# A change to a kernel

A Trainium2 kernel in raw Bass. Each change is traced through the code before it is run; then its result is given, and at the end why.

## The inputs

From the reference program:

~~~python
D_MODEL = 1024
BATCH = 1
SEQ = 256
DEPTH = 2
DEC_BATCH = 1
DEC_SEQ = 1024
PAST_LEN = 512
GRID_W = 64
DN_DK = 128
DN_DV = 128
DN_HEADS = (D_MODEL // 2) // DN_DV
DN_WIDTH = DN_HEADS * DN_DV
DN_CHUNK = 64
CONV_W = 3
SC_GROUPS = 4
SC_WIDTH = D_MODEL // 4
FO_GROUPS = 4
FO_GROUP_W = (D_MODEL // 4) // FO_GROUPS
FO_WIDTH = FO_GROUPS * FO_GROUP_W
D_MIX = DN_WIDTH + SC_WIDTH + FO_WIDTH
IN_SPLITS = (3 * DN_WIDTH, DN_WIDTH, DN_HEADS, DN_HEADS, DN_HEADS, DN_HEADS,
             SC_WIDTH, SC_WIDTH, SC_WIDTH, FO_WIDTH)
D_IN = sum(IN_SPLITS)
N_EXPERTS = 16
EC_CAPACITY = 2
D_EXPERT = 1024
N_MOD = 6
RMS_EPS = 1e-6
POS_BASE = 10000.0
kernel_name = 'hybrid_deltanet_conv_fourier_ec_diffusion_step'
_drawn_inputs = setup_inputs
def setup_inputs(seed: int = 0) -> dict:
    key = jax.random.key(seed)
    ks = jax.random.split(key, 24)
    f32 = jnp.float32
    nrm = lambda k, shape, s: jax.random.normal(k, shape, f32) * s
    dt = jnp.exp(jax.random.uniform(ks[11], (DEPTH, 2, DN_HEADS), f32,
                                    minval=math.log(1e-3), maxval=math.log(1e-1)))
    return {
        'x_prompt': nrm(ks[0], (BATCH, SEQ, D_MODEL), 1.0),
        'x_sample': nrm(ks[1], (DEC_BATCH, DEC_SEQ, D_MODEL), 1.0),
        'state_delta': nrm(ks[2], (DEC_BATCH, DEPTH, 2, DN_HEADS, DN_DK, DN_DV), DN_DK ** -0.5),
        'c': nrm(ks[3], (DEC_BATCH, D_MODEL), 1.0),
        'c_ctx': nrm(ks[4], (D_MODEL,), 1.0),
        'w_ada': nrm(ks[5], (DEPTH, D_MODEL, N_MOD * D_MODEL), 0.5 * D_MODEL ** -0.5),
        'b_ada': nrm(ks[6], (DEPTH, N_MOD * D_MODEL), 0.02),
        'norm1_w': 1.0 + nrm(ks[7], (DEPTH, D_MODEL), 0.02),
        'norm2_w': 1.0 + nrm(ks[8], (DEPTH, D_MODEL), 0.02),
        'w_in': nrm(ks[9], (DEPTH, D_MODEL, D_IN), D_MODEL ** -0.5),
        'dn_conv_w': nrm(ks[10], (DEPTH, CONV_W, 3 * DN_WIDTH), CONV_W ** -0.5),
        'dn_a_log': jnp.log(jax.random.uniform(ks[12], (DEPTH, 2, DN_HEADS), f32, minval=1.0, maxval=16.0)),
        'dn_dt_bias': jnp.log(jnp.expm1(dt)),
        'dn_norm_w': 1.0 + nrm(ks[13], (DEPTH, DN_DV), 0.02),
        'sc_conv_w': nrm(ks[14], (DEPTH, CONV_W, SC_WIDTH), CONV_W ** -0.5),
        'w_out': nrm(ks[15], (DEPTH, D_MIX, D_MODEL), D_MIX ** -0.5),
        'w_router': nrm(ks[16], (DEPTH, D_MODEL, N_EXPERTS), D_MODEL ** -0.5),
        'w_gate': nrm(ks[17], (DEPTH, N_EXPERTS, D_MODEL, D_EXPERT), D_MODEL ** -0.5),
        'w_up': nrm(ks[18], (DEPTH, N_EXPERTS, D_MODEL, D_EXPERT), D_MODEL ** -0.5),
        'w_down': nrm(ks[19], (DEPTH, N_EXPERTS, D_EXPERT, D_MODEL), D_EXPERT ** -0.5),
        'final_norm_w': 1.0 + nrm(ks[20], (D_MODEL,), 0.02),
    }
def setup_inputs(seed=0):
    import zlib
    import numpy as np
    out = dict(_drawn_inputs(seed))
    spreads = {}
    factors = {'state_delta': 5.7, 'norm2_w': 6.567, 'dn_norm_w': 8.0, 'final_norm_w': 2.945}
    for name, (base, spread) in spreads.items():
        noise = np.random.default_rng([zlib.crc32(name.encode()), seed]).standard_normal(out[name].shape)
        drawn = base * np.exp(spread * noise) if base else spread * noise
        out[name] = jnp.asarray(drawn.astype(out[name].dtype))
    for name, factor in factors.items():
        out[name] = (out[name] * factor).astype(out[name].dtype)
    return out
~~~

## The kernel

This version passes the check below. Parts that the changes do not touch are left out, as marked.

~~~python
from contextlib import ExitStack
import concourse.bass as bass
from concourse import mybir
F32 = mybir.dt.float32
BF16 = mybir.dt.bfloat16
U32 = mybir.dt.uint32
I32 = mybir.dt.int32
ALU = mybir.AluOpType
ACT = mybir.ActivationFunctionType
AX = mybir.AxisListType
ds = bass.ds
P = 128
D = 1024
KT = D // P
DEPTH = 2
LAT, CTX = 1024, 256
LT, CT = LAT // P, CTX // P
T = LT + CT
N = T * P
HEADS = 4
DNW = HEADS * P
SCW = FOW = 256
SC0 = 3 * DNW + DNW + 4 * HEADS
EXPERTS = 16
CAPL, CAPC = 2 * LAT // EXPERTS, 2 * CTX // EXPERTS
CAP = CAPL + CAPC
LEVELS = [1, 2, 4, 8, 16, 32, 64]
EPS = 1e-6
BANK = 512
R_ADA, R_N1, R_N2, R_DNC, R_SCC, R_DNN = 0, 48, 56, 64, 100, 106
ROWS = 107
SH1, SC1, G1, SH2, SC2, G2 = 0, 8, 16, 24, 32, 40
# ... lines 33 to 37 left out
def trunk(nc, x_prompt, x_sample, state_delta, c, c_ctx, w_ada, b_ada, norm1_w, norm2_w, w_in, dn_conv_w,
          dn_a_log, dn_dt_bias, dn_norm_w, sc_conv_w, w_out, w_router, w_gate, w_up, w_down, final_norm_w,
          consts, dft_lat, dft_ctx, pos_row, pos_col, y_prompt, y_sample, new_state):
    xres = nc.dram_tensor("xres", (N, D), F32, kind="Internal").ap()
    xnorm = nc.dram_tensor("xnorm", (N, D), F32, kind="Internal").ap()
    with ExitStack() as ctx:
        def sb(name, shape, dt=F32):
            return ctx.enter_context(nc.sbuf_tensor(name, shape, dt))
        def sem(name):
            return ctx.enter_context(nc.semaphore(name))
        ring = sb("ring", [P, 6 * 4096])
        hT = ring[:, 0:KT * N].rearrange("p (k n) -> p k n", k=KT)
        yT = ring[:, KT * N:2 * KT * N]
        hw = ring[:, 2 * KT * N:].rearrange("p (j k c) -> p j k c", j=4, k=KT)
        area = sb("area", [P, 19200])
        kq = area[:, 0:2560].rearrange("p (c j n) -> p c j n", j=2, n=P)
        ktok = area[:, 2560:3840].rearrange("p (c n) -> p c n", n=P)
        vtok = area[:, 3840:5120].rearrange("p (c n) -> p c n", n=P)
        zT = area[:, 5120:6400]
# ... lines 57 to 59 left out
        spare = [area[:, at:at + N] for at in range(6400, 19200, N)]
# ... lines 61 to 63 left out
        ident, ones, triF, triB = (cst[:, P * i:P * i + P] for i in range(4))
# ... lines 65 to 68 left out
        eps_col = cst[:, P * 22:P * 22 + 1]
        qscale_col = cst[:, P * 22 + 1:P * 22 + 2]
# ... lines 71 to 85 stand in the diff
        small = sb("small", [P, 64])
        tw = sb("tw", [P, 2, 17])
        ix = sb("ix", [P, 2, 17], U32)
        cur = sb("cur", [P, 2, 2])
        curi = sb("curi", [P, 2, 2], U32)
# ... lines 91 to 98 stand in the diff
        ti = area[0:EXPERTS, 17312:17312 + CAP].bitcast(U32)
        tf = area[0:EXPERTS, 17472:17472 + CAP]
        xeL = [area[:, 1024 * i:1024 * i + 1024] for i in range(2)]
# ... lines 102 to 104 left out
        yeT = area[:, 7936:9216].rearrange("p (k n) -> p k n", k=KT)
        yeL = [area[:, 9216 + 1024 * i:10240 + 1024 * i] for i in range(2)]
        yeC = [area[0:CAPC, 11264 + 1024 * i:12288 + 1024 * i] for i in range(2)]
# ... lines 108 to 113 stand in the diff
            return col.unsqueeze(len(col.shape)).to_broadcast(list(col.shape) + [n])
        def over(mat, n):
            return mat.unsqueeze(1).to_broadcast([P, n, P])
        local = []
        def lsem(name):
            s = sem(name)
            local.append(s)
            return s
        loaded = [lsem(f"loaded{i}") for i in range(8)]
        stored = lsem("stored")
        act_step, dve_step, pool_step = lsem("act_step"), lsem("dve_step"), lsem("pool_step")
        mm_a, mm_b, mm_c, mm_d, mm_e = (lsem(f"mm_{x}") for x in "abcde")
# ... lines 126 to 145 stand in the diff
        scattered = [sem("scattered_lat"), sem("scattered_ctx")]
        SCAN, PREV, SEEN, last_of, visited, n = [], {}, {}, {}, {}, 0
# ... lines 148 to 192 left out
        xres_t = xres.rearrange("(t p) d -> t p d", p=P)
        xnorm_t = xnorm.rearrange("(t p) d -> t p d", p=P)
        xs_t = x_sample[0].rearrange("(t p) d -> t p d", p=P)
# ... lines 196 to 204 left out
        def _(sp):
            def load_ring(slot, e):
                w = (wg, wu, wg, wu, wd, wd)[slot]
                half = (0, 0, 1, 1, 0, 1)[slot]
                src = w[ds(e, 1), :, 512 * half:512 * half + 512].rearrange("a (k p) f -> p (a k) f", p=P)
                sp.dma_start(ring[:, 4096 * slot:4096 * slot + 4096].rearrange("p (k f) -> p k f", k=KT),
                             src).then_inc(ring_landed[slot], 16)
# ... lines 212 to 294 stand in the diff
                            sp.wait_ge(mm_a, 8)
                        sp.dma_start(table(i, half), dft_lat[i, :, 512 * half:512 * half + 512].rearrange(
                            "(k p) c -> p k c", p=P)).then_inc(loaded[0], 16)
# ... lines 298 to 318 left out
                for s in (2, 3, 4):
                    load_ring(s, l * EXPERTS)
# ... lines 321 to 330 stand in the diff
            sp.dma_start(g1b[:, 0, :], final_norm_w.rearrange("(a d) -> a d", a=1).to_broadcast([P, D])
                         ).then_inc(loaded[0], 16)
            for t in range(T + 1):
# ... lines 334 to 338 left out
                if t >= 1:
                    sp.wait_ge(dv_b, t)
                    dst = ys_t[t - 1] if t - 1 < LT else yp_t[t - 1 - LT]
# ... lines 342 to 345 left out
        def _(pe):
            mm = nc.tensor.matmul
# ... lines 348 to 377 stand in the diff
                    for k in range(KT):
                        at = (2 + 2 * (t % 2)) * BANK + P * k
# ... lines 380 to 387 left out
                pe.wait_ge(dv_a, 1)
                mm(ps[:, BANK:BANK + 4 * T], triF, gs[:, Q_G, 0:4, :], start=True, stop=True)
# ... lines 390 to 419 stand in the diff
                    for cc in range(T):
                        last = transposes(chunks(PAB[0])[:, cc], kq[:, cc, 0])
# ... lines 422 to 454 left out
                    for i, s in enumerate(LEVELS[1:]):
# ... lines 456 to 465 left out
                        if i < 5:
                            for d in range(2):
                                pe.wait_ge(dv_e, 2 + 2 * i + d + 1)
# ... lines 469 to 474 stand in the diff
                    for step, live in SCAN:
                        for n, x, cc in live:
# ... lines 477 to 487 left out
                        for n, x, cc in live:
                            pe.wait_ge(vnew_sb, 2 * n + 2)
# ... lines 490 to 503 stand in the diff
                            pe.wait_ge(ac_a, 1)
                        if n == 3:
# ... lines 506 to 512 left out
                        if n == 7:
                            pe.wait_ge(dv_a, 3)
# ... lines 515 to 521 stand in the diff
                    for g, (a, b) in enumerate(GROUPS):
                        n = 3 * t + g
                        if n >= 2:
                            pe.wait_ge(ac_b, n - 1)
                        dst = ps[:, 2 * BANK * (n % 2):2 * BANK * (n % 2) + 2 * BANK]
                        for cc in range(a, b):
# ... lines 528 to 533 stand in the diff
                for t in range(2):
                    Y = YF(t)
                    for half in range(3):
                        lo, hi = SPANS[half]
                        dst = ps[:, (4 + n % 2) * BANK:(4 + n % 2) * BANK + hi - lo]
# ... lines 539 to 588 left out
                def gather_T(b):
                    E = epoch[b]
# ... lines 591 to 598 left out
                def slot(i):
                    return ring[:, 4096 * i:4096 * i + 4096].rearrange("p (k f) -> p k f", k=KT)
                def arrived(i):
# ... lines 602 to 608 stand in the diff
                        for m in range(KT):
                            half = m // 4
# ... lines 611 to 615 left out
                            for i in range(2):
                                at = (4 + m % 2) * BANK + CAP * i
# ... lines 618 to 635 left out
                        for m in range(KT):
# ... lines 637 to 641 left out
                            at = (6 + m % 2) * BANK
# ... lines 643 to 646 left out
                            if m % 4 == 3:
                                pe.wait_ge(E["dn_ps"], m + 1)
                                pe.sem_inc(ring_free[4 + half], 1)
# ... lines 650 to 656 stand in the diff
                meet(pe, "pe")
        @block.scalar
        def _(act):
# ... lines 660 to 671 stand in the diff
                        if t >= 1:
                            act.wait_ge(ac_a, t)
# ... lines 674 to 677 left out
                    if t >= 1:
                        u, s = t - 1, int(t - 1 >= LT)
                        act.wait_ge(mm_d, u + 1)
                        for k in range(4):
                            at = (2 + 2 * (u % 2)) * BANK + P * k
# ... lines 683 to 697 left out
                f(gs[:, Q_GL], ps[:, 2 * BANK:2 * BANK + 8 * T].rearrange("p (j t) -> p j t", t=T), ACT.Exp
                  ).then_inc(ac_c, 1)
# ... lines 700 to 723 stand in the diff
                          ).then_inc(rn, 1)
                    act.wait_ge(mm_c, 1)
# ... lines 726 to 740 left out
                    for stp, live in SCAN:
                        for n, x, cc in live:
                            act.wait_ge(vnew_ps, n + 1)
                            if stp:
                                act.wait_ge(upd_ps, PREV[n] + 1)
# ... lines 746 to 751 stand in the diff
                for t in range(2):
                    act.wait_ge(mm_a, 4 * t + 1)
# ... lines 754 to 760 left out
                for n in range(6):
                    t, (a, b) = n // 3, GROUPS[n % 3]
# ... lines 763 to 768 stand in the diff
                    act.wait_ge(po_a, t + 1)
# ... lines 770 to 786 left out
                def modulate(b):
                    E = epoch[b]
# ... lines 789 to 793 left out
                with act.Fori(0, EXPERTS // 2):
                    for b in range(2):
                        E = epoch[b]
# ... lines 797 to 828 left out
        def _(dve):
            v = nc.vector
            step = Steps(dve, dve_step)
# ... lines 832 to 834 left out
            v.memset(tw[:], 0.0)
# ... lines 836 to 861 stand in the diff
                        step(v.tensor_scalar(small[:, 10 + t:11 + t], small[:, t:t + 1], 1.0 / D, EPS, ALU.mult, ALU.add))
                        v.reciprocal(small[:, 10 + t:11 + t], small[:, 10 + t:11 + t]).then_inc(dv_a, 1)
# ... lines 864 to 906 left out
                with dve.Fori(0, HEADS) as h:
# ... lines 908 to 952 left out
                    for i in range(6):
                        for d in range(2):
                            dve.wait_ge(mm_e, 7 + 6 * i + 2 + d + 1)
# ... lines 956 to 961 stand in the diff
                    for stp, live in SCAN:
# ... lines 963 to 983 left out
                    step(v.tensor_scalar(small[:, 10:10 + T], small[:, 0:T], 1.0 / P, EPS, ALU.mult, ALU.add))
                    v.reciprocal(small[:, 10:10 + T], small[:, 10:10 + T]).then_inc(dv_b, 1)
# ... lines 986 to 995 stand in the diff
                    v.tensor_tensor(spare[1], PAB[1], spare[0], ALU.mult).then_inc(dv_a, 1)
                    dve.wait_ge(dv_a, 2 * t + 1)
                    dve.wait_ge(ac_c, t + 1)
                    for tap, (di, si) in ((0, (1, 0)), (4, (0, 1))):
                        for lo, hi in SEGS:
                            ins = v.scalar_tensor_tensor(out=spare[2][:, lo + di:hi - si], in0=spare[1][:, lo + si:hi - di],
# ... lines 1002 to 1064 left out
                def modulate(b):
                    E = epoch[b]
# ... lines 1067 to 1070 left out
                    v.tensor_tensor(xeT[b][:, :, CAPL:CAP], ps[:, 2 * BANK:2 * BANK + CAPC * KT].rearrange(
                        "p (k n) -> p k n", k=KT), spread(A2[:, :, 1], CAPC), ALU.mult).then_inc(E["moe_dve"], 1)
                    dve.wait_ge(E["moe_dve"], 1)
# ... lines 1074 to 1080 stand in the diff
                            dve.wait_ge(E["gate_sb"], m + 1)
                            at = (4 + m % 2) * BANK + CAP
                            v.tensor_tensor(hid[:, m, :], ps[:, at:at + CAP], sg[:, m % 2], ALU.mult
                                            ).then_inc(E["hid_sb"], 1)
                        dve.wait_ge(ep_go[1 - b]["dve"], 1)
                        dve.sem_clear(ep_go[1 - b]["dve"])
# ... lines 1087 to 1092 stand in the diff
                meet(dve, "dve")
            step.reset()
            dve.wait_ge(loaded[0], 16)
            for t in range(T):
# ... lines 1097 to 1102 left out
                v.scalar_tensor_tensor(out=xn[t % 2], in0=xt[t % 2], scalar=small[:, 10 + t:11 + t], in1=g1b[:, 0, :],
                                       op0=ALU.mult, op1=ALU.mult).then_inc(dv_b, 1)
        @block.gpsimd
# ... lines 1106 to 1115 stand in the diff
                        g.tensor_tensor(U[:, d], U[:, d], spread(hs[:, Q_B, d], P), ALU.mult).then_inc(po_b, 1)
                    meet_pool(pool)
# ... lines 1118 to 1123 left out
                def gather(b, e):
                    E = epoch[b]
# ... lines 1126 to 1134 left out
                for x in ("pe", "act", "dve"):
                    pool.sem_inc(ep_go[1][x], 1)
                with pool.Fori(0, EXPERTS // 2) as i:
# ... lines 1138 to 1143 stand in the diff
                                ap=curi[0:n, b, s:s + 1], axis=0), in_=src, in_offset=None,
                                compute_op=ALU.add).then_inc(scattered[s], 16)
# ... lines 1146 to 1170 left out
    row, col = i[:, None], i[None, :]
# ... lines 1172 to 1200 left out
    for i, shape in enumerate(_OUTS):
# ... lines 1202 to 1205 left out
~~~

## The check

Each version is built for the chip and then run in the instruction-level simulator with its race detector on. The run must end, and the outputs must be finite and agree with the reference within bounds. A version can fail by a data race, a semaphore race, a deadlock, NaN or inf, wrong values, a read of memory that it has not written, or a refusal by the build. The simulator fills memory that was never written with NaN and refuses most reads of bytes that still belong to an earlier tile.

## Change 1, to the kernel above

~~~diff
--- before.py
+++ after.py
@@ -71,15 +71,23 @@
         identb = sb("identb", [P, P], BF16)
         bigb = sb("bigb", [P, 2, P], BF16)
         condT = sb("condT", [P, 2, KT])
-        rows = sb("rows", [P, P])
-        cols = sb("cols", [P, P])
+        rows = ring[:, 24320:24576].rearrange("p (l n) -> p l n", l=2)
+        allcols = sb("allcols", [P, DEPTH, ROWS])
+        cols = sb("cols", [P, ROWS])
         mod = sb("mod", [P, 48, 2])
         A1 = sb("A1", [P, KT, 2])
         A2 = sb("A2", [P, KT, 2])
         g1b = sb("g1b", [P, 2, D])
+        crow = g1b[0:16, 0, 0:P]
+        modrow = g1b[0:2].rearrange("p s d -> p (s d)")
         w16 = sb("w16", [P, KT, 16])
         wr = sb("wr", [P, KT, EXPERTS])
         alog = sb("alog", [P, 2, 8])
+        def ada_buffers(region):
+            cut = region.rearrange("p (i k c) -> p i k c", i=5, k=KT)
+            return [cut[:, 0], cut[:, 1]], cut[:, 2], cut[:, 3:5].rearrange("p i k c -> p (i k) c")
+        ada_head = ada_buffers(yT[:, 4 * N:8 * N])
+        ada_moe = ada_buffers(area[:, 13632:18752])
         gs = sb("gs", [P, 8, 8, T])
         hs = sb("hs", [P, 8, 2, T])
         hcw = sb("hcw", [P, 16])
@@ -91,8 +99,9 @@
         xt = [area[:, 1024 * i:1024 * i + 1024] for i in range(2)]
         xn = [area[:, 1024 * i:1024 * i + 1024] for i in (2, 3)]
         h2T = [area[:, 1024 * i:1024 * i + 1024].rearrange("p (k n) -> p k n", k=KT) for i in (4, 5)]
-        ada = [area[:, at:at + 4096].rearrange("p (k c) -> p k c", k=KT) for at in (6400, 10496, 14592)]
-        wo = ada
+        ada0 = [ring[:, at:at + 4096].rearrange("p (k c) -> p k c", k=KT) for at in range(0, 16384, 4096)]
+        x0 = [area[:, 1024 * t:1024 * t + 1024] for t in range(LT)]
+        wo = [area[:, at:at + 4096].rearrange("p (k c) -> p k c", k=KT) for at in (6400, 10496)]
         affT = area[0:EXPERTS, 14592:14592 + N]
         work = area[0:EXPERTS, 14592 + N:14592 + 2 * N]
         tv = area[0:EXPERTS, 17152:17152 + CAP]
@@ -108,6 +117,8 @@
         sg = area[:, 13312:13632].rearrange("p (b n) -> p b n", b=2)
         ps = ctx.enter_context(nc.psum_tensor("ps", [P, 8 * BANK], F32))
         PAB = [ps[:, 0:N], ps[:, 3 * BANK:3 * BANK + N]]
+        PZ = ps[:, 4 * BANK:4 * BANK + N]
+        diag = [area[:, at:at + 1024].rearrange("p (k n) -> p k n", k=KT) for at in (4096, 5120)]
         def chunks(ap):
             return ap.rearrange("p (c n) -> p c n", n=P)
         def spread(col, n):
@@ -126,20 +137,25 @@
         dv_a, dv_b, dv_c, dv_d, dv_e, dv_f = (lsem(f"dv_{x}") for x in "abcdef")
         ac_a, ac_b, ac_c, ac_d, ac_e = (lsem(f"ac_{x}") for x in "abcde")
         po_a, po_b = lsem("po_a"), lsem("po_b")
+        ada_in = [lsem("ada_in0"), lsem("ada_in1")]
+        ada_used, ada_sums, ada_ps = lsem("ada_used"), lsem("ada_sums"), lsem("ada_ps")
         hs_ready, hcw_ready, conv0, rn, dec, lsig, dv_g = (lsem(x) for x in (
             "hs_ready", "hcw_ready", "conv0", "rn", "dec", "lsig", "dv_g"))
         ks_ps, vprime, vnew_ps, vnew_sb, upd_ps, o_half, o_done = (lsem(x) for x in (
             "ks_ps", "vprime", "vnew_ps", "vnew_sb", "upd_ps", "o_half", "o_done"))
         st = [lsem(f"st{i}") for i in range(4)]
+        rows_in = lsem("rows_in")
         arrive = sem("arrive")
         go = {x: sem(f"go_{x}") for x in ("pe", "act", "dve", "sp")}
-        hw_landed, hw_free = sem("hw_landed"), sem("hw_free")
+        hw_landed, hw_free = [sem("hw_landed"), sem("hz_landed")], [sem("hw_free"), sem("hz_free")]
+        ada_landed, ada_free = sem("ada_landed"), sem("ada_free")
         ring_landed = [sem(f"ring_landed{i}") for i in range(6)]
         ring_free = [sem(f"ring_free{i}") for i in range(6)]
         epoch = []
         for b in range(2):
             e = {n: sem(f"{n}{b}") for n in ("gathered_lat", "gathered_ctx", "xe_ps", "xe_sb", "gu_ps", "gate_sb", "hid_sb", "dn_ps",
-                                             "ye_ch", "ye_ps", "ye_sb", "moe_dve")}
+                                             "ye_ch", "ye_ps", "ye_sb", "moe_dve",
+                                             "ada_sum", "ada_ps", "ada_out")}
             epoch.append(e)
         ep_arrive = [sem(f"ep_arrive{b}") for b in range(2)]
         ep_go = [{x: sem(f"ep_go_{x}{b}") for x in ("pe", "act", "dve")} for b in range(2)]
@@ -212,83 +228,89 @@
             def take(s):
                 sp.wait_ge(s, 1)
                 sp.sem_clear(s)
+            def load_heads(l, col, part):
+                for j in (range(3), range(3, 4))[part]:
+                    sp.dma_start(hw[:, j], w_in[ds(l, 1), :, ds(col(j), P)].rearrange(
+                        "a (k p) c -> p (a k) c", p=P)).then_inc(hw_landed[part], 16)
+            def load_ada(buf, layer, m, s):
+                sp.dma_start(buf, w_ada[ds(layer, 1), :, ds(m * P, P)].rearrange("a (k p) c -> p (a k) c", p=P)
+                             ).then_inc(s, 16)
+            sp.dma_start(crow[0:8, :], c[0].rearrange("(r p) -> r p", p=P)).then_inc(loaded[0], 16)
+            sp.dma_start(crow[8:16, :], c_ctx.rearrange("(r p) -> r p", p=P)).then_inc(loaded[0], 16)
             sp.dma_start(cst[:], consts).then_inc(loaded[0], 16)
-            sp.dma_start(rows[0:8, :], c[0].rearrange("(r p) -> r p", p=P)).then_inc(loaded[0], 16)
-            sp.dma_start(rows[8:16, :], c_ctx.rearrange("(r p) -> r p", p=P)).then_inc(loaded[0], 16)
-            sp.dma_start(xres[LAT:N, :], x_prompt[0]).then_inc(stored, 16)
             for half in range(2):
-                sp.dma_start(area[64 * half:64 * half + 64, 7168:7680], pos_col).then_inc(loaded[1], 16)
+                sp.dma_start(area[64 * half:64 * half + 64, 12288:12800], pos_col).then_inc(loaded[1], 16)
             for t in range(LT):
-                b = t % 2
-                if t >= 2:
-                    sp.wait_ge(st[b], 16 * (t // 2))
-                sp.dma_start(xt[b], xs_t[t]).then_inc(loaded[2 + b], 16)
+                sp.dma_start(x0[t], xs_t[t]).then_inc(loaded[2 + t % 2], 16)
                 for half in range(2):
                     r = 2 * t + half
-                    sp.dma_start(area[64 * half:64 * half + 64, 6656 - 512 * b:7168 - 512 * b],
-                                 pos_row[r:r + 1, :].to_broadcast([64, 512])).then_inc(loaded[2 + b], 16)
+                    sp.dma_start(area[64 * half:64 * half + 64, 8192 + 512 * t:8704 + 512 * t],
+                                 pos_row[r:r + 1, :].to_broadcast([64, 512])).then_inc(loaded[2 + t % 2], 16)
+                if t % 2:
+                    j = t // 2
+                    sp.dma_start(ada0[j], w_ada[0, :, 512 * j:512 * j + 512].rearrange("(k p) c -> p k c", p=P)
+                                 ).then_inc(loaded[4 + j], 16)
+            sp.dma_start(xres[LAT:N, :], x_prompt[0]).then_inc(stored, 16)
+            for i in range(DEPTH):
+                for r0, src in ((R_ADA, b_ada), (R_N1, norm1_w), (R_N2, norm2_w), (R_DNN, dn_norm_w)):
+                    n = src.shape[1] // P
+                    sp.dma_start(rows[r0:r0 + n, i, :], src[i].rearrange("(r p) -> r p", p=P)).then_inc(rows_in, 16)
+                for r0, src in ((R_DNC, dn_conv_w), (R_SCC, sc_conv_w)):
+                    n = src.shape[1] * src.shape[2] // P
+                    sp.dma_start(rows[r0:r0 + n, i, :], src[i].rearrange("j (r p) -> (j r) p", p=P)
+                                 ).then_inc(rows_in, 16)
+            for t in range(LT):
                 sp.wait_ge(dv_a, 2 * (t + 1))
-                sp.dma_start(xres_t[t], xt[b]).then_inc(st[b], 16)
-            sp.wait_ge(stored, 16)
-            for b in range(2):
-                sp.wait_ge(st[b], 16 * LT // 2)
+                sp.dma_start(xres_t[t], x0[t]).then_inc(stored, 16)
+            sp.wait_ge(stored, 16 * (LT + 1))
             meet(sp, "sp")
             with sp.Fori(0, DEPTH) as l:
-                for r0, src in ((R_ADA, b_ada), (R_N1, norm1_w), (R_N2, norm2_w), (R_DNN, dn_norm_w)):
-                    n = src.shape[1] // P
-                    sp.dma_start(rows[r0:r0 + n, :], src[ds(l, 1), :].rearrange("a (r p) -> (a r) p", p=P)
-                                 ).then_inc(loaded[0], 16)
-                for r0, src in ((R_DNC, dn_conv_w), (R_SCC, sc_conv_w)):
-                    n = src.shape[1] * src.shape[2] // P
-                    sp.dma_start(rows[r0:r0 + n, :], src[ds(l, 1), :, :].rearrange("a j (r p) -> (a j r) p", p=P)
-                                 ).then_inc(loaded[0], 16)
-                for i, src in enumerate((dn_a_log, dn_dt_bias)):
-                    sp.dma_start(alog[:, i, :], src[ds(l, 1), :, :].rearrange("a s h -> a (s h)")
-                                 .to_broadcast([P, 8])).then_inc(loaded[0], 16)
-                sp.dma_start(w16[:], w_in[ds(l, 1), :, 4 * DNW:4 * DNW + 16].rearrange("a (k p) c -> p (a k) c", p=P)
-                             ).then_inc(loaded[1], 16)
-                sp.dma_start(wr[:], w_router[ds(l, 1), :, :].rearrange("a (k p) c -> p (a k) c", p=P)
-                             ).then_inc(loaded[1], 16)
-                def load_ada(j):
-                    if j >= 3:
-                        sp.wait_ge(mm_a, j - 2)
-                    sp.dma_start(ada[j % 3], w_ada[ds(l, 1), :, 512 * j:512 * j + 512].rearrange(
-                        "a (k p) c -> p (a k) c", p=P)).then_inc(loaded[2 + j % 3], 16)
-                for j in range(12):
-                    load_ada(j)
                 for t in range(T):
                     if t >= 2:
                         sp.wait_ge(dv_b, t - 1)
                         sp.wait_ge(ac_a, t - 1)
                     sp.dma_start(xt[t % 2], xres_t[t]).then_inc(loaded[5 + t % 2], 16)
-                sp.wait_ge(loaded[1], 32)
+                    if t == 1:
+                        for i, src in enumerate((dn_a_log, dn_dt_bias)):
+                            sp.dma_start(alog[:, i, :], src[ds(l, 1), :, :].rearrange("a s h -> a (s h)")
+                                         .to_broadcast([P, 8])).then_inc(loaded[0], 16)
+                        sp.dma_start(w16[:], w_in[ds(l, 1), :, 4 * DNW:4 * DNW + 16].rearrange(
+                            "a (k p) c -> p (a k) c", p=P)).then_inc(loaded[0], 16)
+                        sp.dma_start(wr[:], w_router[ds(l, 1), :, :].rearrange("a (k p) c -> p (a k) c", p=P)
+                                     ).then_inc(loaded[0], 16)
+                        load_heads(l, lambda j: j * DNW, 0)
+                        load_heads(l, lambda j: j * DNW, 1)
+                sp.wait_ge(loaded[0], 64)
                 meet(sp, "sp")
-                def load_heads(col):
-                    for j in range(4):
-                        sp.dma_start(hw[:, j], w_in[ds(l, 1), :, ds(col(j), P)].rearrange(
-                            "a (k p) c -> p (a k) c", p=P)).then_inc(hw_landed, 16)
-                load_heads(lambda j: j * DNW)
                 meet(sp, "sp")
                 def head(h, following):
                     for s in range(2):
                         sp.dma_start(chain[:, s, 0], sd[ds(l * 8 + h + 4 * s, 1)].rearrange("a k v -> (a k) v")
                                      ).then_inc(loaded[0], 16)
-                    take(hw_free)
-                    load_heads(following)
+                    for i in range(8):
+                        if i >= 2:
+                            sp.wait_ge(ada_used, i - 1)
+                        load_ada(ada_head[0][i % 2], l, h * 8 + (16 + i), ada_in[i % 2])
+                    take(hw_free[0])
+                    load_heads(l, following, 0)
                     sp.wait_ge(dv_f, 4 * CT)
                     for s in range(2):
                         sp.dma_start(ns[ds(l * 8 + h + 4 * s, 1)].rearrange("a k v -> (a k) v"), chain[:, 2 + s, 0]
                                      ).then_inc(stored, 16)
                     sp.wait_ge(stored, 32)
+                    take(hw_free[1])
+                    load_heads(l, following, 1)
                     meet(sp, "sp")
                 def branch(t):
                     return lambda j: SC0 + (1, 2, 0, 3)[j] * SCW + t * P
                 with sp.Fori(0, HEADS - 1) as h:
                     head(h, lambda j: h * P + (j * DNW + P))
                 head(HEADS - 1, branch(0))
-                take(hw_free)
-                load_heads(branch(1))
-                take(hw_free)
+                for part in range(2):
+                    take(hw_free[part])
+                    load_heads(l, branch(1), part)
+                for part in range(2):
+                    take(hw_free[part])
                 for i in range(2):
                     for half in range(2):
                         if (i, half) == (0, 0):
@@ -321,10 +343,15 @@
                 for i in range(4):
                     sp.wait_ge(st[i], 16 * T // 2)
                 meet(sp, "sp")
+                load_ada(ada_moe[0][0], 1 - l, 0, ada_landed)
                 with sp.Fori(1, EXPERTS) as e:
                     for s in range(6):
                         take(ring_free[s])
                         load_ring(s, l * EXPERTS + e)
+                        if s == 3:
+                            take(ada_free)
+                            load_ada(ada_moe[0][0], 1 - l, e, ada_landed)
+                take(ada_free)
                 for s in range(6):
                     take(ring_free[s])
                 meet(sp, "sp")
@@ -348,30 +375,26 @@
             def transposes(dst, src, n=P):
                 return nc.tensor.transpose(dst, src, ident[0:src.shape[0], 0:src.shape[0]])
             pe.wait_ge(loaded[0], 48)
-            transposes(ps[:, 0:16], rows[0:16, :]).then_inc(mm_a, 1)
+            transposes(ps[:, 0:16], crow).then_inc(mm_a, 1)
+            pe.wait_ge(ac_a, 1)
+            for j in range(4):
+                pe.wait_ge(loaded[4 + j], 16)
+                for k in range(KT):
+                    last = mm(ps[0:2, (1 + j) * BANK:(2 + j) * BANK], condT[:, :, k], ada0[j][:, k, :],
+                              start=(k == 0), stop=(k == KT - 1))
+                last.then_inc(mm_b, 1)
+            pe.wait_ge(rows_in, 16 * 6 * DEPTH)
+            for i in range(DEPTH):
+                last = transposes(ps[:, 5 * BANK + P * i:5 * BANK + P * i + ROWS], rows[0:ROWS, i, :])
+            last.then_inc(mm_c, 1)
+            pe.wait_ge(ac_b, 4)
+            for m in range(16):
+                last = transposes(ps[:, 6 * BANK + 2 * m:6 * BANK + 2 * m + 2], modrow[:, P * m:P * m + P])
+            last.then_inc(mm_d, 1)
             meet(pe, "pe")
             with pe.Fori(0, DEPTH) as l:
-                pe.wait_ge(loaded[0], 16 * 8)
-                transposes(ps[:, BANK:BANK + ROWS], rows[0:ROWS, :]).then_inc(mm_b, 1)
-                for j in range(12):
-                    pe.wait_ge(loaded[2 + j % 3], 16 * (j // 3 + 1))
-                    for m in range(4):
-                        col = 2 * (4 * j + m)
-                        for k in range(KT):
-                            last = mm(ps[:, col:col + 2], ada[j % 3][:, k, P * m:P * m + P], condT[:, :, k],
-                                      start=(k == 0), stop=(k == KT - 1))
-                    last.then_inc(mm_a, 1)
-                for i in range(2):
-                    pe.wait_ge(dv_c, i + 1)
-                    for k in range(KT):
-                        last = mm(ps[:, (2 + 2 * i) * BANK + P * k:(2 + 2 * i) * BANK + P * k + P], ones,
-                                  spare[2 * i + 0][:, 0:1024].rearrange("p (k n) -> p k n", k=KT)[:, k],
-                                  start=True, stop=True)
-                    last.then_inc(mm_c, 1)
                 for t in range(T):
                     pe.wait_ge(dv_b, t + 1)
-                    if t == 0:
-                        pe.wait_ge(ac_c, 2)
                     if t >= 2:
                         pe.wait_ge(dv_d, 4 * (t - 1))
                         pe.wait_ge(ac_b, 4 * (t - 1))
@@ -390,30 +413,29 @@
                 mm(ps[:, BANK + 4 * T:BANK + 8 * T], triB, gs[:, Q_G, 4:8, :], start=True, stop=True)
                 mm(ps[:, 2 * BANK:2 * BANK + 8 * T], ones, gs[:, Q_G, :, :], start=True, stop=True).then_inc(mm_b, 1)
                 meet(pe, "pe")
-                def project(j, dst):
-                    for k in range(KT):
+                def head_weights(part):
+                    pe.wait_ge(hw_landed[part], (48, 16)[part])
+                    pe.sem_clear(hw_landed[part])
+                def project(j, dst, part=range(KT)):
+                    for k in part:
                         for a, b in SPANS:
                             last = mm(dst[:, a:b], hw[:, j, k, :], hT[:, k, a:b], start=(k == 0), stop=(k == KT - 1))
                     return last
                 with pe.Fori(0, HEADS) as h:
-                    pe.wait_ge(hw_landed, 64)
-                    pe.sem_clear(hw_landed)
-                    for j in range(4):
+                    head_weights(0)
+                    for j in range(3):
                         if j >= 2:
                             pe.wait_ge(dv_a, j - 1)
                         last = project(j, PAB[j % 2])
                         last.then_inc(mm_a, 1)
+                    pe.wait_ge(mm_a, 3)
+                    pe.sem_inc(hw_free[0], 1)
                     for j in range(2):
-                        if j == 0:
-                            pe.wait_ge(mm_a, 4)
-                            pe.sem_inc(hw_free, 1)
                         pe.wait_ge(ac_b, j + 1)
-                        if j == 0:
+                        if j == 1:
                             pe.wait_ge(dv_a, 3)
-                        else:
-                            pe.wait_ge(ac_c, 1)
                         for a, b in SPANS:
-                            last = mm(PAB[j][:, a:b], ones, spare[4 + j][:, a:b], start=True, stop=True)
+                            last = mm(PAB[1 - j][:, a:b], ones, spare[4 + j][:, a:b], start=True, stop=True)
                         last.then_inc(mm_b, 1)
                     pe.wait_ge(dv_b, 2)
                     pe.wait_ge(ac_d, 2)
@@ -469,6 +491,12 @@
                                 for cc in range(T):
                                     last = transposes(chunks(PAB[d])[:, cc], U[:, d, cc])
                                 last.then_inc(mm_e, 1)
+                    pe.wait_ge(ada_sums, 16)
+                    for i in range(16):
+                        last = mm(ps[:, 7 * BANK + i:7 * BANK + i + 1], ada_head[2][:, i, :], ones[:, 0:1],
+                                  start=True, stop=True)
+                    last.then_inc(ada_ps, 1)
+                    head_weights(1)
                     pe.wait_ge(po_b, 2)
                     pe.wait_ge(loaded[0], 32)
                     pe.wait_ge(dv_e, 14 + 1)
@@ -490,14 +518,24 @@
                             mm(XB(x)[:, P:2 * P], ktok[:, cc], chain[:, x, 3], start=True, stop=True)
                             mm(XB(x)[:, 0:P], QK[:, x % 2, cc], chain[:, x, 2], start=True, stop=True
                                ).then_inc(upd_ps, 1)
+                            if step >= CT:
+                                k = 2 * (step - CT) + x
+                                if k == 0:
+                                    pe.wait_ge(o_done, 4 * CT)
+                                if k < KT:
+                                    last = project(3, PZ, [k])
+                                if k == KT - 1:
+                                    last.then_inc(mm_a, 1)
+                    pe.wait_ge(mm_a, 4)
+                    pe.sem_inc(hw_free[1], 1)
                     pe.wait_ge(dv_c, 2)
                     for cc in range(T):
                         last = transposes(chunks(PAB[0])[:, cc], oo[:, cc])
                     last.then_inc(mm_c, 1)
                     meet(pe, "pe")
                 for t in range(2):
-                    pe.wait_ge(hw_landed, 64)
-                    pe.sem_clear(hw_landed)
+                    head_weights(0)
+                    head_weights(1)
                     for j in range(4):
                         n = 4 * t + j
                         if n == 2:
@@ -515,7 +553,8 @@
                         last = project(j, PAB[j % 2])
                         last.then_inc(mm_a, 1)
                     pe.wait_ge(mm_a, 4 * t + 4)
-                    pe.sem_inc(hw_free, 1)
+                    for part in range(2):
+                        pe.sem_inc(hw_free[part], 1)
                 pe.wait_ge(ac_a, 4)
                 pe.wait_ge(dv_a, 4)
                 for t in range(2):
@@ -528,6 +567,13 @@
                             last = mm(dst[:, 256 * (cc - a):256 * (cc - a) + 256],
                                       spare[4 + t][:, P * cc:P * cc + P], chdft, start=True, stop=True)
                         last.then_inc(mm_b, 1)
+                for i in range(2):
+                    pe.wait_ge(dv_c, i + 1)
+                    if i == 1:
+                        pe.wait_ge(ac_d, 1)
+                    for k in range(KT):
+                        last = mm(ps[:, 6 * BANK + P * k:6 * BANK + P * k + P], ones, diag[i][:, k], start=True, stop=True)
+                    last.then_inc(mm_d, 1)
                 pe.wait_ge(loaded[0], 16 * 6)
                 pe.wait_ge(ac_b, 6)
                 n = 0
@@ -602,7 +648,7 @@
                     pe.wait_ge(ring_landed[i], 16)
                     pe.sem_clear(ring_landed[i])
                 gather_T(0)
-                with pe.Fori(0, EXPERTS // 2):
+                with pe.Fori(0, EXPERTS // 2) as i:
                     for b in range(2):
                         E = epoch[b]
                         pe.wait_ge(E["xe_sb"], 10)
@@ -650,7 +696,13 @@
                             if m >= 1:
                                 back(m - 1)
                         back(KT - 1).then_inc(E["ye_ps"], 1)
+                        pe.wait_ge(E["ada_sum"], 2)
+                        for i in range(2):
+                            last = mm(ps[:, 4 * BANK + i:4 * BANK + i + 1], ada_moe[2][:, 2 * b + i, :], ones[:, 0:1],
+                                      start=True, stop=True)
+                        last.then_inc(E["ada_ps"], 1)
                         pe.wait_ge(E["ye_sb"], 2)
+                        pe.wait_ge(E["ada_out"], 1)
                         pe.drain().then_inc(ep_arrive[b], 1)
                 pe.wait_ge(ep_go[1]["pe"], 1)
                 pe.sem_clear(ep_go[1]["pe"])
@@ -660,12 +712,12 @@
             f = nc.scalar.activation
             step = Steps(act, act_step)
             act.wait_ge(mm_a, 1)
-            f(condT[:], ps[:, 0:16].rearrange("p (s k) -> p s k", s=2), ACT.Silu)
+            f(condT[:], ps[:, 0:16].rearrange("p (s k) -> p s k", s=2), ACT.Silu).then_inc(ac_a, 1)
+            for j in range(4):
+                act.wait_ge(mm_b, j + 1)
+                f(modrow[:, 512 * j:512 * j + 512], ps[0:2, (1 + j) * BANK:(2 + j) * BANK], ACT.Copy).then_inc(ac_b, 1)
             meet(act, "act")
             with act.Fori(0, DEPTH) as l:
-                for i in range(2):
-                    act.wait_ge(mm_c, i + 1)
-                    f(g1b[:, i, :], ps[:, (2 + 2 * i) * BANK:(4 + 2 * i) * BANK], ACT.Copy).then_inc(ac_c, 1)
                 for t in range(T + 1):
                     if t < T:
                         act.wait_ge(loaded[5 + t % 2], 16 * (t // 2 + 1))
@@ -700,24 +752,22 @@
                 meet(act, "act")
                 with act.Fori(0, HEADS) as h:
                     for j in range(4):
-                        act.wait_ge(mm_a, j + 1)
                         if j < 3:
+                            act.wait_ge(mm_a, j + 1)
                             if j == 0:
                                 act.wait_ge(hcw_ready, 1)
                             f(spare[j], PAB[j % 2], ACT.Copy, scale=hcw[:, 3 + j:4 + j]).then_inc(conv0, 1)
-                        else:
-                            f(zT, PAB[1], ACT.Silu).then_inc(ac_c, 1)
                         if j >= 1:
                             i = j - 1
                             act.wait_ge(dv_a, i + 1)
                             dst = (kq[:, :, 1], kq[:, :, 0], chunks(spare[3]))[i]
                             f(dst, chunks(spare[i]), ACT.Silu).then_inc(ac_a, 1)
-                    act.wait_ge(ac_a, 2)
-                    for i in range(2):
-                        f(chunks(spare[4 + i]), kq[:, :, 1 - i], ACT.Square).then_inc(ac_b, 1)
+                            if i < 2:
+                                act.wait_ge(ac_a, i + 1)
+                                f(chunks(spare[4 + i]), kq[:, :, 1 - i], ACT.Square).then_inc(ac_b, 1)
                     for i in range(2):
                         act.wait_ge(mm_b, i + 1)
-                        f(spare[6 + i], PAB[i], ACT.Ln, bias=eps_col).then_inc(ac_d, 1)
+                        f(spare[6 + i], PAB[1 - i], ACT.Ln, bias=eps_col).then_inc(ac_d, 1)
                     for i in range(2):
                         act.wait_ge(ac_d, i + 1)
                         f(spare[6 + i], spare[6 + i], ACT.Exp, scale=-0.5, bias=(qscale_col if i == 0 else 0.0)
@@ -746,6 +796,8 @@
                             f(chain[:, x, 3], XB(x)[:, 2 * P:3 * P], ACT.Copy, scale=hs[:, Q_END, x % 2, cc:cc + 1]
                               ).then_inc(vnew_sb, 1)
                             f(chain[:, x, 2], XB(x)[:, 2 * P:3 * P], ACT.Copy).then_inc(vnew_sb, 1)
+                    act.wait_ge(mm_a, 4)
+                    f(zT, PZ, ACT.Silu).then_inc(ac_c, 1)
                     act.wait_ge(dv_b, 3)
                     f(small[:, 20:20 + T], small[:, 10:10 + T], ACT.Sqrt).then_inc(ac_b, 1)
                     meet(act, "act")
@@ -763,6 +815,9 @@
                     act.wait_ge(mm_b, n + 1)
                     f(YF(t)[:, a:b], ps[:, 2 * BANK * (n % 2):2 * BANK * (n % 2) + 256 * (b - a)].rearrange(
                         "p (c n) -> p c n", n=256), ACT.Copy).then_inc(ac_b, 1)
+                for i in range(2):
+                    act.wait_ge(mm_d, i + 1)
+                    f(g1b[:, i, :], ps[:, 6 * BANK:8 * BANK], ACT.Copy).then_inc(ac_d, 1)
                 meet(act, "act")
                 for t in range(T):
                     s = int(t >= LT)
@@ -836,26 +891,24 @@
             v.memset(ix[:], 0)
             dve.wait_ge(loaded[1], 32)
             for t in range(LT):
-                b = t % 2
-                dve.wait_ge(loaded[2 + b], 48 * (t // 2 + 1))
-                v.tensor_tensor(xt[b][:, 0:512], xt[b][:, 0:512], area[:, 6656 - 512 * b:7168 - 512 * b], ALU.add
+                dve.wait_ge(loaded[2 + t % 2], 48 * (t // 2 + 1))
+                v.tensor_tensor(x0[t][:, 0:512], x0[t][:, 0:512], area[:, 8192 + 512 * t:8704 + 512 * t], ALU.add
                                 ).then_inc(dv_a, 1)
-                v.tensor_tensor(xt[b][:, 512:1024], xt[b][:, 512:1024], area[:, 7168:7680], ALU.add
+                v.tensor_tensor(x0[t][:, 512:1024], x0[t][:, 512:1024], area[:, 12288:12800], ALU.add
                                 ).then_inc(dv_a, 1)
+            dve.wait_ge(mm_c, 1)
+            v.tensor_copy(allcols[:], ps[:, 5 * BANK:5 * BANK + 2 * P].rearrange("p (l n) -> p l n", l=2)[:, :, 0:ROWS]
+                          ).then_inc(dv_b, 1)
+            dve.wait_ge(mm_d, 1)
+            dve.wait_ge(dv_b, 1)
+            v.tensor_tensor(mod[:, 0:16, :], ps[:, 6 * BANK:6 * BANK + 32].rearrange("p (m s) -> p m s", s=2),
+                            spread(allcols[:, 0, 0:16], 2), ALU.add)
             meet(dve, "dve")
             with dve.Fori(0, DEPTH) as l:
                 step.reset()
-                dve.wait_ge(mm_b, 1)
-                step(v.tensor_copy(cols[:, 0:ROWS], ps[:, BANK:BANK + ROWS]))
-                dve.wait_ge(mm_a, 12)
-                step(v.tensor_tensor(mod[:], ps[:, 0:96].rearrange("p (m s) -> p m s", s=2),
-                                     spread(cols[:, 0:48], 2), ALU.add))
-                for A, sc, r in ((A1, SC1, R_N1), (A2, SC2, R_N2)):
-                    step(v.scalar_tensor_tensor(out=A[:], in0=mod[:, sc:sc + KT, :], scalar=1.0,
-                                                in1=spread(cols[:, r:r + KT], 2), op0=ALU.add, op1=ALU.mult))
-                for i in range(2):
-                    v.tensor_tensor(spare[2 * i][:, 0:1024].rearrange("p (k n) -> p k n", k=KT), over(ident, KT),
-                                    spread(mod[:, G1:G1 + KT, i], P), ALU.mult).then_inc(dv_c, 1)
+                step(v.tensor_copy(cols[:], allcols[:, ds(l, 1), :].rearrange("p a n -> p (a n)")))
+                step(v.scalar_tensor_tensor(out=A1[:], in0=mod[:, SC1:SC1 + KT, :], scalar=1.0,
+                                            in1=spread(cols[:, R_N1:R_N1 + KT], 2), op0=ALU.add, op1=ALU.mult))
                 for t in range(T + 1):
                     if t < T:
                         dve.wait_ge(ac_a, t + 1)
@@ -956,6 +1009,9 @@
                             v.copy_predicated(U[:, d], over((upper, lower)[d][i + 1], T), chunks(PAB[d])
                                               ).then_inc(dv_e, 1)
                     dve.wait_ge(mm_e, 7 + 6 * 5 + 4)
+                    dve.wait_ge(ada_ps, 1)
+                    v.tensor_tensor(mod[:, ds(h * 8 + 16, 8), :], ps[:, 7 * BANK:7 * BANK + 16].rearrange(
+                        "p (m s) -> p m s", s=2), spread(cols[:, ds(h * 8 + 16, 8)], 2), ALU.add)
                     v.memset(oo, 0.0)
                     v.memset(chain[:, 2:4, 0], 0.0).then_inc(dv_e, 1)
                     dve.wait_ge(dv_e, 15)
@@ -986,10 +1042,16 @@
                     dve.wait_ge(ac_b, 3)
                     v.tensor_tensor(oo, oo, spread(small[:, 20:20 + T], P), ALU.mult).then_inc(dv_c, 1)
                     dve.wait_ge(mm_c, 3)
+                    dve.wait_ge(ac_c, 1)
                     v.scalar_tensor_tensor(out=yT[:, ds(h * N, N)], in0=PAB[0], scalar=cols[:, R_DNN:R_DNN + 1],
                                            in1=zT, op0=ALU.mult, op1=ALU.mult)
                     meet(dve, "dve")
                 step.reset()
+                v.scalar_tensor_tensor(out=A2[:], in0=mod[:, SC2:SC2 + KT, :], scalar=1.0,
+                                       in1=spread(cols[:, R_N2:R_N2 + KT], 2), op0=ALU.add, op1=ALU.mult)
+                for i in range(2):
+                    v.tensor_tensor(diag[i], over(ident, KT), spread(mod[:, G1:G1 + KT, i], P), ALU.mult
+                                    ).then_inc(dv_c, 1)
                 for t in range(2):
                     dve.wait_ge(mm_a, 4 * t + 2)
                     dve.wait_ge(ac_a, 2 * t + 1)
@@ -1074,7 +1136,7 @@
                     v.tensor_tensor(xeT[b][:, :, CAPL:CAP], xeT[b][:, :, CAPL:CAP],
                                     spread(mod[:, SH2:SH2 + KT, 1], CAPC), ALU.add).then_inc(E["xe_sb"], 2)
                 modulate(0)
-                with dve.Fori(0, EXPERTS // 2):
+                with dve.Fori(0, EXPERTS // 2) as i:
                     for b in range(2):
                         E = epoch[b]
                         for m in range(KT):
@@ -1087,6 +1149,11 @@
                         modulate(1 - b)
                         dve.wait_ge(E["ye_ps"], 1)
                         v.tensor_scalar(yeL[b], ps[:, 0:D], cur[:, b, 0:1], None, ALU.mult).then_inc(E["ye_sb"], 1)
+                        dve.wait_ge(E["ada_ps"], 1)
+                        v.tensor_tensor(mod[:, ds(i * 2 + b, 1), :].rearrange("p a s -> p (a s)"),
+                                        ps[:, 4 * BANK:4 * BANK + 2],
+                                        allcols[:, ds(1 - l, 1), ds(i * 2 + b, 1)].rearrange("p a m -> p (a m)")
+                                        .to_broadcast([P, 2]), ALU.add).then_inc(E["ada_out"], 1)
                         dve.drain().then_inc(ep_arrive[b], 1)
                 dve.wait_ge(ep_go[1]["dve"], 1)
                 dve.sem_clear(ep_go[1]["dve"])
@@ -1106,10 +1173,31 @@
         def _(pool):
             g = nc.gpsimd
             meet_pool(pool)
+            def ada_tile(buf, prod, sums, at, done, chain_sem, n0):
+                n = n0
+                def then(ins):
+                    nonlocal n
+                    n += 1
+                    ins.then_inc(chain_sem, 1)
+                    pool.wait_ge(chain_sem, n)
+                for s in range(2):
+                    then(g.tensor_tensor(prod, buf, spread(condT[:, s, :], P), ALU.mult))
+                    then(g.tensor_tensor(prod[:, 0:4], prod[:, 0:4], prod[:, 4:8], ALU.add))
+                    then(g.tensor_tensor(prod[:, 0:2], prod[:, 0:2], prod[:, 2:4], ALU.add))
+                    g.tensor_tensor(sums[:, at + s, :], prod[:, 0], prod[:, 1], ALU.add).then_inc(done, 1)
+                return n
             with pool.Fori(0, DEPTH) as l:
                 meet_pool(pool)
                 meet_pool(pool)
                 with pool.Fori(0, HEADS):
+                    n = 0
+                    for i in range(8):
+                        pool.wait_ge(ada_in[i % 2], 16 * (i // 2 + 1))
+                        if i:
+                            pool.wait_ge(ada_sums, 2 * i)
+                        n = ada_tile(ada_head[0][i % 2], ada_head[1], ada_head[2], 2 * i, ada_sums, pool_step, n)
+                        pool.wait_ge(ada_sums, 2 * i + 2)
+                        pool.sem_inc(ada_used, 1)
                     for d in range(2):
                         pool.wait_ge(dv_e, 13 + d)
                         pool.wait_ge(hs_ready, 1)
@@ -1138,6 +1226,12 @@
                     for b in range(2):
                         E = epoch[b]
                         gather(1 - b, i * 2 + (b + 1))
+                        pool.wait_ge(ada_landed, 16)
+                        pool.sem_clear(ada_landed)
+                        ada_tile(ada_moe[0][0], ada_moe[1], ada_moe[2], 2 * b, E["ada_sum"], pool_step, 0)
+                        pool.wait_ge(E["ada_sum"], 2)
+                        pool.sem_clear(pool_step)
+                        pool.sem_inc(ada_free, 1)
                         pool.wait_ge(E["ye_sb"], 2)
                         for s, (src, n) in enumerate(((yeL[b], CAPL), (yeC[b], CAPC))):
                             g.indirect_dma_start(out=xres, out_offset=bass.IndirectOffsetOnAxis(
~~~

### Trace

1. Hunks in order.
- Buffers: `rows` becomes ring columns 24320:24576; `allcols` is new; `crow` and `modrow` alias `g1b`; `ada_head` lies in yT[4N:8N] and `ada_moe` in area 13632:18752.
- `ada0` lies in ring 0:16384, `x0` in area 0:8192, `wo` loses a buffer; `PZ` starts at bank 4; `diag` lies in area 4096:6144.
- Semaphores: `ada_in`, `ada_used`, `ada_sums`, `ada_ps`, `rows_in`, `ada_landed`, `ada_free`, paired `hw_landed`/`hw_free`, and three epoch names.
- SP: the prelude issues all loads without reuse waits; head loads are split into parts; ada tiles are streamed.
- PE: prelude ada matmuls for 16 columns; z projection moves into SCAN; norm matmuls swap PAB halves; diag and ada sums are added.
- ACT, DVE and Pool change to match.

2. Prelude aliases. `crow` is g1b[0:16, 0, 0:128] and `modrow` overlaps it. PE transposes `crow` (mm_a), ACT writes condT (ac_a), PE multiplies, and only after `act.wait_ge(mm_b, j + 1)` is modrow written. Every overwrite follows the transpose. `rows` lies inside hw[:, 3] (23552:24576), but the head loads come after `meet`, which follows the PE transposes counted by mm_c. `rows_in` is waited at 16*6*2 = 192: six DMAs per layer, a full total. This part is ordered.

3. Prelude shapes. condT[:, :, k] is [128,2], ada0[j][:, k, :] is [128,512], and the output [2,512] is one bank. Sixteen transposes of [2,128] give 32 columns in bank 6, read as (m s). DVE waits mm_d and its own dv_b before reading allcols. The layout agrees with mod[:, m, s].

4. Prelude x0 counts. Does each wait name its own DMAs? SP runs `sp.dma_start(x0[t], xs_t[t]).then_inc(loaded[2 + t % 2], 16)` plus two pos_row copies on the same semaphore: 48 per t. Formerly `if t >= 2: sp.wait_ge(st[b], 16 * (t // 2))` kept t=2 from being issued until tile 0 was stored, hence after tile 0's 48 was consumed. That wait is removed. Now t=0, 2, 4 and 6 all add to loaded[2], total 192, with no SP wait between them.

DVE still waits `dve.wait_ge(loaded[2 + t % 2], 48 * (t // 2 + 1))`: 48 at t=0, 96 at t=2, 144 at t=4, 192 at t=6. Only the last is a total.

5. Can other increments meet the 48? The Trainium skill's DMA page says one DMA's 16 increments come from engines that finish independently, that completion is not FIFO per issuing engine, and that two in-flight DMAs sharing a semaphore can let a wait pass before the earlier one lands. HWDGE posts 16-k at once: a [64,512] copy on k=16 adds as its engines finish. The t=2 copies can thus supply increments while x0[0] is incomplete. The following `v.tensor_tensor(x0[t][:, 0:512], ...)` then reads an unfinished x0[0]. No line orders the t=2 issue behind the t=0 wait. The same holds for loaded[3] at t=1, 3 and 5. This is a fault at the start of the program. By contrast loaded[4+j] carries one DMA each, and `loaded[1]` is waited at its total of 32.

6. Prelude stores. SP waits dv_a 2(t+1), counted by one in-order engine, then stores x0[t]; `stored` is waited at 16*9, a total. Closed.

7. Layer load phase. loaded[0] receives alog twice, w16 and wr: 64, waited as 64. hw_landed[0] gets 48 and hw_landed[1] gets 16, matching `(48, 16)[part]`. Closed.

8. Norm matmuls in the head. Now j=0 writes `PAB[1 - j]` = PAB[1], guarded only by `pe.wait_ge(ac_b, 1)`. PAB[1] held projection j=1. ACT order: j=0 copy; j=1 copy of PAB[1], then dv_a>=1, Silu, Square raising ac_b to 1. So ac_b 1 implies dv_a 1, not dv_a 2. Formerly the j=3 projection waited `dv_a, j - 1` = 2 before touching PAB[1]; that loop now stops at j=2, which waits dv_a 1. The dv_a 3 wait comes only at j=1, for PAB[0].

Does DVE read PAB[1] before dv_a 2? The head's conv lines are left out. However, the old project waits used dv_a as the release of PAB, so the release of PAB[1] appears to be lost. It would be an unordered PSUM write against a read, later than step 5.

9. Head ada stream. Load i>=2 waits ada_used i-1; tile i-2's use raises ada_used to i-1. Pool waits ada_in[i%2] at 16*(i//2+1) with one load of that parity in flight, so this split is sound. PE waits ada_sums 16 = 8*2, writes bank 7 columns 0:16, and DVE's mod add precedes the dv_e 15 that PE awaits. Pool's sums write on the last s reads prod before the next multiply, per core on its own partitions. Closed for the printed lines.

10. z projection. k = 2*(step-2)+x covers 0..7 in steps 2..5, each k with start at 0 and stop at 7; last raises mm_a to 4, then hw_free[1] is released. ACT waits mm_a 4 and writes zT; DVE waits ac_c 1. The XB banks are not printed, so their overlap with banks 4 to 6 stays open.

11. MoE stream. There is one load before the loop and fifteen inside it; sixteen Pool uses raise ada_free sixteen times, taken fifteen plus one. ada_landed is cleared before ada_free rises. PE's ada sum uses bank 4 after all hid_sb are in and waits ada_out before arriving. Area 13632:18752 overlaps routing scratch; the meet that separates them is partly unprinted. No deadlock is visible.

12. Weighing. The first fault met is step 5: partial waits on loaded[2] and loaded[3] that increments of later tiles' DMAs can satisfy, visible entirely in printed lines. Step 8 is second, a PSUM data race resting on left-out conv reads. The forecast is a semaphore race in the prelude, with a data race as the alternative.

Verdict before the run: it fails with a semaphore race (chance of passing: 22 in 100).

### Result

The version failed with a semaphore race.

~~~text
SemaphoreRace: DVE (I-3807) waits for semaphore $102 loaded2 >= 48, which can be met by SP (I-57) (incremented it to 16), SP (I-58) (incremented it to 32), SP (I-59) (incremented it to 48) and also by SP (I-66) (incremented it to 96), SP (I-71) (incremented it to 112), SP (I-72) (incremented it to 128): on hardware the wait may pass after either.
~~~

## Trying a fix

Steps 4 and 5 found this fault: DVE's `loaded2 >= 48` counts SP's I-57 to I-59, tile 0's loads, but I-66, I-71 and I-72, tile 2's loads, can also supply it. One semaphore per tile keeps all loads in flight. Step 8's likely unguarded PAB[1] write gets its `dv_a` wait back.

~~~diff
--- before.py
+++ after.py
@@ -146,4 +146,5 @@
         st = [lsem(f"st{i}") for i in range(4)]
         rows_in = lsem("rows_in")
+        tile_in = [lsem(f"tile_in{i}") for i in range(LT)]
         arrive = sem("arrive")
         go = {x: sem(f"go_{x}") for x in ("pe", "act", "dve", "sp")}
@@ -242,9 +243,9 @@
                 sp.dma_start(area[64 * half:64 * half + 64, 12288:12800], pos_col).then_inc(loaded[1], 16)
             for t in range(LT):
-                sp.dma_start(x0[t], xs_t[t]).then_inc(loaded[2 + t % 2], 16)
+                sp.dma_start(x0[t], xs_t[t]).then_inc(tile_in[t], 16)
                 for half in range(2):
                     r = 2 * t + half
                     sp.dma_start(area[64 * half:64 * half + 64, 8192 + 512 * t:8704 + 512 * t],
-                                 pos_row[r:r + 1, :].to_broadcast([64, 512])).then_inc(loaded[2 + t % 2], 16)
+                                 pos_row[r:r + 1, :].to_broadcast([64, 512])).then_inc(tile_in[t], 16)
                 if t % 2:
                     j = t // 2
@@ -433,6 +434,5 @@
                     for j in range(2):
                         pe.wait_ge(ac_b, j + 1)
-                        if j == 1:
-                            pe.wait_ge(dv_a, 3)
+                        pe.wait_ge(dv_a, j + 2)
                         for a, b in SPANS:
                             last = mm(PAB[1 - j][:, a:b], ones, spare[4 + j][:, a:b], start=True, stop=True)
@@ -892,5 +892,5 @@
             dve.wait_ge(loaded[1], 32)
             for t in range(LT):
-                dve.wait_ge(loaded[2 + t % 2], 48 * (t // 2 + 1))
+                dve.wait_ge(tile_in[t], 48)
                 v.tensor_tensor(x0[t][:, 0:512], x0[t][:, 0:512], area[:, 8192 + 512 * t:8704 + 512 * t], ALU.add
                                 ).then_inc(dv_a, 1)
~~~

Each `tile_in[t]` receives exactly three increments of 16, and DVE waits for the total of 48, so no other tile's load can meet the wait. The new names join `local`, which the meets likely clear. Eight more semaphores should fit. The norm matmul into PAB[1] now waits for `dv_a` 2, which needs nothing later from PE. The left-out XB banks beside `PZ`, and waits on `loaded` in left-out lines, remain the main risk. Chance of passing: 66 in 100.

The patched version failed with a data race.

~~~text
RaceCondition: Single-core race (core 0)
WRITE(ring) without proper synchronization with prior op READ(ring) which is Pool instruction #9, but this WRITE is only synchronized with Pool instructions through #8.
Prior Instruction I-4947 :  PL TensorTensor wait:S[pool_step]>=3 out=[dt.float32@ring_set+18432:[[24576, 128], [1, 128]]] in=[dt.float32@ring_set+17408:[[24576, 128], [1, 128]], dt.float32@ring_set+17536:[[24576, 128], [1, 128]]] op=AluOpType.add  update:S[ada_sums]++1
Current Instruction I-4948 :  PL TensorTensor out=[dt.float32@ring_set+17408:[[24576, 128], [1, 1024]]] in=[dt.float32@ring_set+15360:[[24576, 128], [1, 1024]], dt.float32@condT_set+8:[[16, 128], [1, 8], [0, 128]]] op=AluOpType.mult  update:S[pool_step]++1
~~~

### A second try, on top of the first

The first fault is gone: the run no longer reports loaded[2], and it had hidden a Pool fault. I-4947 is the last add of pass s=0 in `ada_tile`: it reads prod[:, 0] and prod[:, 1], at ring 17408 and 17536, and raises ada_sums. I-4948 is the multiply of s=1, with condT offset by 8 elements, and writes all of prod from 17408. Waits reach only Pool instruction #8; the reader is #9. `then` waits after the first three instructions of a pass, but the last add, which signals `done` instead, has no wait before s=1. Step 9 called this order sound by program order. The repair has to wait for the first increment of `done`. That is ada_sums 2*i+1 in the head, and ada_sum 1 in the MoE call, which shares the slip, so the base is passed in.

~~~diff
--- before.py
+++ after.py
@@ -1174,5 +1174,5 @@
             g = nc.gpsimd
             meet_pool(pool)
-            def ada_tile(buf, prod, sums, at, done, chain_sem, n0):
+            def ada_tile(buf, prod, sums, at, done, chain_sem, n0, base):
                 n = n0
                 def then(ins):
@@ -1186,4 +1186,6 @@
                     then(g.tensor_tensor(prod[:, 0:2], prod[:, 0:2], prod[:, 2:4], ALU.add))
                     g.tensor_tensor(sums[:, at + s, :], prod[:, 0], prod[:, 1], ALU.add).then_inc(done, 1)
+                    if s == 0:
+                        pool.wait_ge(done, base + 1)
                 return n
             with pool.Fori(0, DEPTH) as l:
@@ -1196,5 +1198,5 @@
                         if i:
                             pool.wait_ge(ada_sums, 2 * i)
-                        n = ada_tile(ada_head[0][i % 2], ada_head[1], ada_head[2], 2 * i, ada_sums, pool_step, n)
+                        n = ada_tile(ada_head[0][i % 2], ada_head[1], ada_head[2], 2 * i, ada_sums, pool_step, n, 2 * i)
                         pool.wait_ge(ada_sums, 2 * i + 2)
                         pool.sem_inc(ada_used, 1)
@@ -1229,5 +1231,5 @@
                         pool.wait_ge(ada_landed, 16)
                         pool.sem_clear(ada_landed)
-                        ada_tile(ada_moe[0][0], ada_moe[1], ada_moe[2], 2 * b, E["ada_sum"], pool_step, 0)
+                        ada_tile(ada_moe[0][0], ada_moe[1], ada_moe[2], 2 * b, E["ada_sum"], pool_step, 0, 0)
                         pool.wait_ge(E["ada_sum"], 2)
                         pool.sem_clear(pool_step)
~~~

Every read of `prod` is now complete before the next multiply: inside a tile by the new wait, between tiles by the waits the callers already make. In the head the counts run 1, 3, up to 15; in the MoE loop the wait is for 1. Each is raised by Pool's own preceding add, so no deadlock arises. The risk lies in later phases that this race hid: the XB banks beside `PZ`, the MoE scratch region, and resets in left-out lines. Chance of passing: 66 in 100.

The patched version passed the check.

The run confirms that the loads and Pool's reuse of `prod` now pass the check; the patched version was not run on a chip. The first try's semaphore per tile cures the race on the loads and lets them all be issued without a reuse wait. The last try's wait gives the check the order it asks for on `prod`; no need for it on a chip is shown. The MoE wait and the PAB[1] wait were not tested alone, and the latter guessed at left-out conv lines. The first try's "I-66, I-71 and I-72, tile 2's loads" is false: I-71 and I-72 are tile 4's first two.

## Why change 1 failed

The deciding rule is in the Trainium skill's DMA page: two DMAs in flight on one semaphore can fill each other's count. Here nothing ordered the later tiles' increments after the wait or after the increments that it counted, so only the full total named the loads. Before the change, `sp.wait_ge(st[b], 16 * (t // 2))` held a tile's loads until the buffer's previous tile had been stored, which follows DVE's add. A chip can be harmed too: the page reports stale reads measured on trn2 from this pattern. This kernel was not run on one.

The runs showed a second fault. The check does not take Pool's program order as completion: a Pool instruction that overwrites `prod` needs a wait that covers the add that last read it, or an explicit drain after that add. The skill's GPSIMD page puts the hazard on a chip between different Q7 cores, on partitions that one wrote and another reads. Here each core stays on its own partitions, so no harm on a chip is shown for this one.

The trace in hindsight. The forecast was right about the first failure. Steps 4 and 5 decided it, with partial waits at 48, 96 and 144 where only 192 is a total.

Step 9 closed Pool's reuse of `prod` on the ground that each core keeps to its own partitions. The first try's run contradicts that closing as far as the check goes: the last add of the s=0 pass was unordered with the next multiply. The last try's wait removed that race.

Step 8's suspicion, a write to PAB[1] with only dv_a 1 implied, rested on left-out conv lines, as it said. The first try gave that write a wait for dv_a 2, so whether the failing version would have stopped there was not run.

Steps 10 and 11 left the XB banks and a partly unprinted meet open. The patched version passed with both as they were, so the check found no fault there.

To carry over. When a change lets several tiles' DMA loads go out without the reuse wait that used to pace them, check every wait on a semaphore those loads share: a partial count is safe only if every increment that it leaves out is ordered after the wait or after the increments that it counts. Otherwise wait for the total, give each tile a semaphore of its own, or restore such an order. When Pool overwrites a scratch buffer that it has read, this check also asks for a wait or an explicit drain that covers the last read, not only the steps of the chain before it.
